# A change to a kernel

A Trainium2 kernel in raw Bass. Each change is traced through the code before it is run; then its result is given, and at the end why.

## The inputs

From the reference program:

~~~python
D_MODEL = 1024
BATCH = 1
SEQ = 1024
DEPTH = 1
HYENA_WIDTH = D_MODEL // 2
ATTN_WIDTH = D_MODEL - HYENA_WIDTH
ATTN_HEAD_DIM = 64
ATTN_HEADS = ATTN_WIDTH // (2 * ATTN_HEAD_DIM)
IN_WIDTH = 3 * HYENA_WIDTH + 3 * ATTN_WIDTH
FILTER_EMB_DIM = 33
FILTER_ORDER = 64
FILTER_TARGET = 1e-2
FILTER_FAST_DECAY_PCT = 0.3
FILTER_SLOW_DECAY_PCT = 1.5
D_FF = 4 * D_MODEL
ROPE_THETA = 10000.0
Q_BLOCK = 128
NORM_EPS = 1e-6
SUBLN_EPS = 1e-5
F32 = jnp.float32
_first_inputs = first_inputs
_narrow_inputs = first_inputs
BRANCH_WIDTH = D_MODEL // 4
N_BRANCHES = 3
SB_HEADS = 4
SB_HEAD_DIM = BRANCH_WIDTH // SB_HEADS
SB_BLOCK = 128
HGRN_HEADS = 4
HGRN_HEAD_DIM = BRANCH_WIDTH // HGRN_HEADS
HGRN_EXP_CLIP = 60.0
GLA_HEADS = 4
GLA_VALUE_DIM = BRANCH_WIDTH // GLA_HEADS
GLA_KEY_DIM = GLA_VALUE_DIM // 2
GLA_KEY_WIDTH = GLA_HEADS * GLA_KEY_DIM
GLA_GATE_RANK = 16
GLA_TAU = 16.0
CHUNK = 64
NORM_EPS_2 = 1e-5
DEEPNORM_ALPHA = (2 * DEPTH) ** 0.25
HEAD_DIM = 64
def setup_inputs(seed=0):
    out = dict(first_inputs(seed))
    for name, value in second_inputs(seed + 1).items():
        if name != "x":
            out[name + "_2"] = value
    for name, value in third_inputs(seed + 2).items():
        if name != "x":
            out[name + "_3"] = value
    return out
def setup_inputs(seed=0):
    import zlib
    import numpy as np
    out = dict(_drawn_inputs(seed))
    spreads = {}
    factors = {'lam_k2': 8.0, 'gla_gate_b_2': 5.481}
    for name, (base, spread) in spreads.items():
        noise = np.random.default_rng([zlib.crc32(name.encode()), seed]).standard_normal(out[name].shape)
        drawn = base * np.exp(spread * noise) if base else spread * noise
        out[name] = jnp.asarray(drawn.astype(out[name].dtype))
    for name, factor in factors.items():
        out[name] = (out[name] * factor).astype(out[name].dtype)
    return out
~~~

## The kernel

This version passes the check below. Parts that the changes do not touch are left out, as marked.

~~~python
import math
from contextlib import ExitStack
import numpy as np
import concourse.bass as bass
from concourse import mybir
P = 128
T = 1024
HT = 512
D = 1024
KD = D // P
F32 = mybir.dt.float32
ALU = mybir.AluOpType
ACT = mybir.ActivationFunctionType
AX = mybir.AxisListType
class Stage:
# ... lines 16 to 28 left out
    def sem(self, name):
        self.sems.append(self.nc.alloc_semaphore(f"{self.name}_{name}"))
        return self.sems[-1]
class Chain:
    def __init__(self, eng, sem):
        self.eng, self.sem, self.done, self.base, self.n = eng, sem, 0, 0, 0
    def step(self, ins):
        self.n += 1
        ins.then_inc(self.sem, 1)
        self.eng.wait_ge(self.sem, self.base + self.n)
    def loop(self, i, per):
        self.base, self.n = self.done + i * per, 0
    def looped(self, times, per):
        assert self.n == per, (self.n, per)
        self.done += times * per
        self.base, self.n = self.done, 0
# ... lines 45 to 55 left out
def project(nc, name, act, KT, w, J, KC, dst=None, out=None, epilogue="copy",
            norm=None, feed=None, also=None):
# ... lines 58 to 60 left out
    with Stage(nc, name) as r:
        W = [r.sb(f"w{s}", [P, KC * P + extra]) for s in range(2)]
# ... lines 63 to 75 left out
        own = r.sem("dve_own")
# ... lines 77 to 80 left out
        if norm is not None:
# ... lines 82 to 85 left out
            gained, sq_ready, sq_used, var_ready, rstd_ready, act_own = (
# ... lines 87 to 103 left out
        with nc.Block() as block:
# ... lines 105 to 152 left out
            def _(dve):
# ... lines 154 to 164 left out
                def take(i, u):
                    dve.wait_ge(chunks, (i * 2 + u + 1) * NCH + 2)
                    if epilogue == "copy" and out is not None:
                        dve.wait_ge(ev_free[u], i * 16 + 16)
                        if norm is None:
                            ins = nc.vector.tensor_copy(ev[u][:, :], acc[u][:, :])
                        else:
                            ins = nc.vector.tensor_tensor(ev[u][:, :], acc[u][:, :], rstd[:, :], ALU.mult)
# ... lines 173 to 248 left out
def normalise(nc, name, src, dst, ones, gain, eps, add_to=None, beta=None):
    with Stage(nc, name) as r:
# ... lines 251 to 257 left out
        own, act_own = r.sem("dve_own"), r.sem("act_own")
# ... lines 259 to 311 left out
def head_norm(nc, name, src, dsts, heads_ones, width, gain, eps, scale=1.0, gate=None, gate_kind=None,
# ... lines 313 to 315 left out
    with Stage(nc, name) as r:
        X, G, A = ([r.sb(f"{n}{s}", [P, T]) for s in range(3)] for n in "xga")
# ... lines 318 to 330 left out
        with nc.Block() as block:
# ... lines 332 to 382 left out
            def _(dve):
                ch = Chain(dve, own)
                for j in range(N):
                    ins = nc.vector.tensor_scalar(scaled_gain[:, j:j + 1], gain[j], scales[j], None, ALU.mult)
# ... lines 387 to 395 left out
                def finish(j):
# ... lines 397 to 402 left out
                    ins = nc.vector.scalar_tensor_tensor(x, x, scaled_gain[:, j:j + 1], rstd[j % 2][:, :],
                                                         ALU.mult, ALU.mult)
                    if beta is not None:
                        ch.step(ins)
                        ins = nc.vector.tensor_scalar(x, x, beta[j], None, ALU.add)
# ... lines 408 to 436 left out
HW = 512
HC = HW // P
FO = 64
# ... lines 440 to 450 left out
    jobs = [("norm", 0)]
# ... lines 452 to 454 left out
def first_projection(nc, xT, gain, ones, ident, w, attn_rows, taps, x0_rows, g_rows, g_nat, zT, w1, w2, w3, w4, cols,
                     decay, sum_f, dif_f):
    jobs = first_jobs()
    ring_order = [job for job in jobs if job[0] != "tile"]
    ring_no = {job: n for n, job in enumerate(ring_order)}
    with Stage(nc, "first") as r:
# ... lines 461 to 463 left out
        W = [r.sb(f"w{s}", [P, KD * P]) for s in range(2)]
        ev = [r.sb(f"ev{s}", [P, T]) for s in range(2)]
        raw, x1 = r.sb("raw", [P, T]), r.sb("x1", [P, T])
# ... lines 467 to 470 left out
        C, dec, bw = r.sb("cols", [FO, 4]), r.sb("dec", [P, KD, HW]), r.sb("bw", [P, HW])
        acc = [r.ps(f"acc{s}", [P, T]) for s in range(2)]
        ring = [r.ps(f"ring{s}", [P, KD, P]) for s in range(2)]
# ... lines 474 to 481 left out
        made = r.sem("ring_made")
        freed = [r.sem(f"ring_freed{s}") for s in range(2)]
        arg_ready, h_ready, own, act_own = (r.sem(n) for n in ("arg_ready", "h_ready", "dve_own", "act_own"))
        def flat(job):
            return ring[ring_no[job] % 2][:, :, :].rearrange("p c t -> p (c t)")
        def await_made(eng, job):
            eng.wait_ge(made, ring_no[job] + 1)
        with nc.Block() as block:
# ... lines 490 to 502 left out
            def _(pe):
                for job in jobs:
# ... lines 505 to 544 left out
                    else:
                        pe.wait_ge(g_ready, m + 1)
                        by_parity = g[m % 2][:, :].rearrange("p (m e) -> p e m", e=2)
# ... lines 548 to 552 left out
            def _(act):
# ... lines 554 to 560 left out
                for job in jobs:
# ... lines 562 to 565 left out
                    elif what == "turn":
                        await_made(act, job)
                        nc.scalar.activation(g_nat[:, :, m * P:(m + 1) * P], ring[ring_no[job] % 2][:, :, :], ACT.Copy)\
                          .then_inc(freed[ring_no[job] % 2], 1)
            @block.vector
            def _(dve):
                ch = Chain(dve, own)
# ... lines 573 to 576 left out
                nc.vector.tensor_scalar(sq[0][:, :], flat(("norm", 0)), 1.0 / D, EPS, ALU.mult, ALU.add)\
# ... lines 578 to 580 left out
                dve.sem_inc(freed[0], 1)
                def convolve(dst, a, c):
                    t = taps_sb[:, a * HC + c, :]
                    ch.step(nc.vector.tensor_scalar(dst[:, :], raw[:, :], t[:, 1:2], t[:, 3:4], ALU.mult, ALU.add))
                    ch.step(nc.vector.scalar_tensor_tensor(dst[:, 1:T], raw[:, 0:T - 1], t[:, 0:1], dst[:, 1:T],
                                                           ALU.mult, ALU.add))
                    return nc.vector.scalar_tensor_tensor(dst[:, 0:T - 1], raw[:, 1:T], t[:, 2:3], dst[:, 0:T - 1],
                                                          ALU.mult, ALU.add)
                for job in jobs:
                    what, m = job
                    if what == "tile":
                        dve.wait_ge(tile_done, m + 1)
                        if m < 12:
                            c, a = divmod(m, 3)
                            if m == 0:
                                dve.wait_ge(params_in, 16 * 8)
                            ch.step(nc.vector.tensor_tensor(raw[:, :], acc[m % 2][:, :], rstd[:, :], ALU.mult))
# ... lines 598 to 605 left out
                            else:
                                if c >= 2:
                                    dve.wait_ge(g_sent[c % 2], 16 * (c // 2))
                                    dve.wait_ge(made, ring_no[("turn", c - 2)] + 1)
# ... lines 610 to 620 left out
                    elif what == "layer":
                        await_made(dve, job)
                        a, q = arg[:, :], turns[:, :]
                        ch.step(nc.vector.tensor_scalar(a, flat(job)[0:FO, :], C[:, m:m + 1], C[:, 3:4], ALU.add, ALU.mult))
                        dve.sem_inc(freed[ring_no[job] % 2], 1)
# ... lines 626 to 631 left out
                    elif what == "filters":
                        await_made(dve, job)
# ... lines 634 to 636 left out
                        dve.sem_inc(freed[ring_no[job] % 2], 1)
                        ch.step(nc.vector.tensor_tensor(dif_f[:, m, :], sum_f[:, m, :], bw[:, :], ALU.subtract))
                        ch.step(nc.vector.tensor_tensor(sum_f[:, m, :], sum_f[:, m, :], bw[:, :], ALU.add))
            @block.gpsimd
            def _(pool):
                for m in range(24):
                    if m < 12:
                        c, a = divmod(m, 3)
# ... lines 645 to 650 left out
                    else:
                        pool.wait_ge(ev_ready, m - 11)
                        pool.dma_start(attn_rows[m - 12], ev[m % 2][:, :]).then_inc(ev_sent[m % 2], 16)
                for s in range(2):
                    pool.wait_ge(x0_sent[s], 16 * 2)
# ... lines 656 to 715 stand in the diff
    with Stage(nc, "ca") as r:
        SP = r.sb("spec", [P, 2 * KD, HW])
        W = [r.sb(f"w{s}", [P, 4, FT * P]) for s in range(2)]
        raw = [r.sb(f"raw{s}", [P, HW]) for s in range(2)]
        SG, FL, tmp = r.sb("signal", [P, 2, 2, HW]), r.sb("filter", [P, 2, 2, HW]), r.sb("tmp", [P, 4, HW])
        Q, K_ = ([r.sb(f"{n}{s}", [P, T]) for s in range(2)] for n in "qk")
        Xr, C, S_ = r.sb("xr", [P, T]), r.sb("cos", [P, T]), r.sb("sin", [P, T])
        VT = r.sb("vt", [P, T])
        V = [r.sb(f"v{s}", [P, KD, P]) for s in range(2)]
        Pr = [[r.sb(f"p{c}{s}", [P, T]) for s in range(2)] for c in range(2)]
        PT = r.sb("pt", [P, KD, P])
        Y = [r.sb(f"y{s}", [P, T]) for s in range(2)]
        sq, rstd, fix = r.sb("sq", [P, T]), r.sb("rstd", [P, T]), r.sb("fix", [P, T])
        st = r.sb("st", [P, 2, 8])
        bcol, scaled_gain, neg_lam = r.sb("bias", [P, HC]), r.sb("gain", [P, 4]), r.sb("neg_lam", [P, 1])
# ... lines 731 to 733 left out
        ring = [r.ps(f"ring{s}", [P, HT]) for s in range(2)]
        inverse = (sum_f, dif_f)
        xg = [w[:, :, :].rearrange("p a c -> p (a c)") for w in W]
        t1 = tmp[:, :, :].rearrange("p a c -> p (a c)")[:, 0:T]
        conv_out = [x[:, :, :, :].rearrange("p a b c -> p (a b c)")[:, 0:T] for x in (SG, FL)]
        once_in = r.sem("once_in")
        w_in, xg_in = ([r.sem(f"{n}_in{s}") for s in range(2)] for n in ("w", "xg"))
        inv_in = [r.sem(f"inv_in{odd}") for odd in range(2)]
# ... lines 742 to 761 stand in the diff
                half = HD // 2
                def load_rope(h, which):
                    n = 2 * h + which
                    rows, x = ((q_rows, Q), (k_rows, K_))[which]
                    if h >= 2:
                        sp.wait_ge(scored[0], 8 * (h - 1))
                        sp.wait_ge(scored[1], 8 * (h - 1))
                    if n:
                        sp.wait_ge(roped, n)
                    sp.dma_start(x[h % 2][:, :], rows[h]).then_inc(rope_in, 16)
                    for e in range(4):
                        sp.dma_start(Xr[e * half:(e + 1) * half, :], rows[h][(e ^ 1) * half:((e ^ 1) + 1) * half, :])\
                          .then_inc(rope_in, 16)
                def load_wave(f):
                    if f >= 2:
                        await_made(sp, ("even", f - 2, 3))
                    sp.dma_start(W[f % 2][:, :, :], fwd[f]).then_inc(w_in[f % 2], 16)
                def load_inverse(odd):
                    await_made(sp, ("even", FT - 1, 2 + odd))
                    sp.dma_start(inverse[odd][:, :, :], inv[:, odd * KD:(odd + 1) * KD, :]).then_inc(inv_in[odd], 16)
                def load_xg(c):
                    if c < 2:
                        await_made(sp, ("even", FT - 2 + c, 3))
                    else:
                        sp.wait_ge(conv_ready, c - 1)
                    sp.dma_start(xg[c % 2][:, 0:T], x0_rows[c]).then_inc(xg_in[c % 2], 16)
                    sp.dma_start(xg[c % 2][:, T:2 * T], g_rows[c]).then_inc(xg_in[c % 2], 16)
                load_wave(0)
                for dst, x in ((C[:, :], cos), (S_[:, :], sin), (bcol[:, :], bias),
                               (L[:, :, :], lam4.rearrange("(a n) d -> a n d", a=1).broadcast_to([P, 4, HD]))):
                    sp.dma_start(dst, x).then_inc(once_in, 16)
                load_rope(0, 0)
# ... lines 794 to 808 stand in the diff
                            sp.wait_ge(turned, turn_no[("values", h, 1)] + 1)
                            sp.dma_start(VT[:, :], v_rows[h + 1]).then_inc(v_in, 16)
# ... lines 811 to 822 stand in the diff
                        _, f, q = job
                        odd = int(what == "odd")
                        if q == 0 and odd:
                            pe.wait_ge(w_in[f % 2], 16 * (f // 2 + 1))
                        x = (g_nat, g_nat, sum_f, dif_f)[q]
                        for k in range(FT):
                            mm = nc.tensor.matmul(bank(job), W[f % 2][:, q % 2 * 2 + odd, k * P:(k + 1) * P],
# ... lines 830 to 842 stand in the diff
                        nc.tensor.matmul(bank(job), ones[:, :], sq[:, half * HT:(half + 1) * HT], start=True, stop=True)\
                          .then_inc(made, 1)
                    elif what == "values":
                        _, h, b = job
                        pe.wait_ge(v_in, 16 * (h + 1))
# ... lines 848 to 851 left out
                    elif what == "scores":
                        _, h, i = job
                        no = 8 * h + i
                        if i == 0:
                            pe.wait_ge(roped, 2 * h + 2)
                        for c in range(2):
                            pe.wait_ge(exp_done[c], no)
                        for half in range(2):
                            cs = slice(half * HT, (half + 1) * HT)
                            for c in range(2):
                                e = slice(c * HD, (c + 1) * HD)
                                mm = nc.tensor.matmul(S[c][:, cs], Q[h % 2][e, i * P:(i + 1) * P], K_[h % 2][e, cs],
# ... lines 864 to 866 left out
                    elif what == "turn":
# ... lines 868 to 875 left out
                    elif what == "out":
                        _, h, i = job
                        no = 8 * h + i
                        pe.wait_ge(turn_kept, turn_no[("turn", h, i, 1)] + 1)
# ... lines 880 to 882 left out
                        mm.then_inc(o_made, 1)
            @block.scalar
            def _(act):
                ach = Chain(act, act_own)
                act.wait_ge(dots_ready, 1)
# ... lines 888 to 895 stand in the diff
                        nc.scalar.activation(raw[q % 2][:, :], bank(job), ACT.Copy).then_inc(raw_ready, 1)
                        act.wait_ge(raw_ready, 4 * f + q + 1)
                        act.sem_inc(free(job), 1)
                    elif what == "exps":
                        _, h, i = job
                        no = 8 * h + i
                        for c in range(2):
                            act.wait_ge(maxed[c], no + 1)
                            if no >= 2:
                                _, hb, ib = "turn", *divmod(no - 2, 8)
                                act.wait_ge(turned, turn_no[("turn", hb, ib, 1)] + 1)
                            nc.scalar.activation(Pr[c][no % 2][:, :], S[c][:, :], ACT.Exp, bias=st[:, no % 2, c:c + 1],
                                                 scale=scale, accum_out=st[:, no % 2, 2 + c:3 + c]).then_inc(exp_done[c], 1)
                    elif what == "values":
# ... lines 910 to 914 left out
                    elif what == "turn":
# ... lines 916 to 919 left out
                    elif what == "square":
                        h = job[1]
                        act.wait_ge(o_kept, 8 * (h + 1))
                        if h:
                            act.wait_ge(y_ready, h)
                        nc.scalar.activation(sq[:, :], Y[h % 2][:, :], ACT.Square).then_inc(squared, 1)
                    elif what == "finish":
# ... lines 927 to 930 left out
            def _(dve):
                ch = Chain(dve, own)
                dve.wait_ge(once_in, 16 * 4)
                ch.step(nc.vector.tensor_tensor(pr[:, :, :], L[:, 0:4:2, :], L[:, 1:4:2, :], ALU.mult))
                nc.vector.tensor_reduce(dots[:, :], pr[:, :, :], AX.X, ALU.add).then_inc(dots_ready, 1)
                ch.step(nc.vector.tensor_scalar(scaled_gain[:, :], gain[:, :], 1.0 - lam_init, None, ALU.mult))
                dve.wait_ge(lam_exp, 1)
                ch.step(nc.vector.tensor_tensor(neg_lam[:, :], dots[:, 1:2], dots[:, 0:1], ALU.subtract))
# ... lines 939 to 1003 stand in the diff
                        for c in range(2):
                            dve.wait_ge(scored[c], no + 1)
                            m = st[:, no % 2, c:c + 1]
                            ch.step(nc.vector.tensor_reduce(m, S[c][:, :], AX.X, ALU.max))
                            nc.vector.tensor_scalar(m, m, -scale, None, ALU.mult).then_inc(maxed[c], 1)
                    elif what == "weigh":
                        _, h, i = job
                        no = 8 * h + i
                        for c in range(2):
                            dve.wait_ge(exp_done[c], no + 1)
                        s, p0, p1 = no % 2, Pr[0][no % 2][:, :], Pr[1][no % 2][:, :]
                        ch.step(nc.vector.reciprocal(st[:, s, 4:6], st[:, s, 2:4]))
# ... lines 1016 to 1022 stand in the diff
                        if i == 0 and h >= 2:
                            dve.wait_ge(y_sent[h % 2], 16 * (h // 2))
                        nc.vector.tensor_copy(Y[h % 2][:, i * P:(i + 1) * P], O[:, :]).then_inc(o_kept, 1)
                    elif what == "norm":
                        _, h, half = job
                        await_made(dve, job)
                        nc.vector.tensor_scalar(sq[:, half * HT:(half + 1) * HT], bank(job), 1.0 / P, EPS2, ALU.mult, ALU.add)\
                          .then_inc(var_ready, 1)
                        dve.wait_ge(var_ready, 2 * h + half + 1)
                        dve.sem_inc(free(job), 1)
                    elif what == "finish":
                        h = job[1]
                        dve.wait_ge(rstd_ready, h + 1)
                        newton(nc, ch, rstd[:, :], sq[:, :], fix[:, :])
                        y = Y[h % 2][:, :]
                        nc.vector.scalar_tensor_tensor(y, y, scaled_gain[:, h:h + 1], rstd[:, :], ALU.mult, ALU.mult)\
                          .then_inc(y_ready, 1)
# ... lines 1040 to 1057 stand in the diff
    sc = HD ** -0.5
    assert math.frexp(sc)[0] == 0.5
    with Stage(nc, "stick") as r:
        Q, K_, VT, G, SG, Y = ([r.sb(f"{n}{s}", [P if n == "vt" else HD, T]) for s in range(2)]
                               for n in ("q", "k", "vt", "g", "sg", "y"))
        V = [r.sb(f"v{s}", [P, KD, HD]) for s in range(2)]
# ... lines 1064 to 1070 left out
        names = ("padded", "v_turned", "v_ready", "sig_ready", "silu_ready", "q_scaled", "stored", "dve_own",
                 "act_own", "pool_own", "z_ready", "exp_ready", "log_ready", "sp_ready", "lb_ready", "run_ready", "tail_ready", "logw_ready",
                 "w_ready", "pv_done", "y_ready")
        (padded, v_turned, v_ready, sig_ready, silu_ready, q_scaled, stored, dve_own, act_own, pool_own, z_ready, exp_ready, log_ready,
         sp_ready, lb_ready, run_ready, tail_ready, logw_ready, w_ready, pv_done, y_ready) = (r.sem(n) for n in names)
# ... lines 1076 to 1089 left out
        with nc.Block() as block:
            @block.sync
            def _(sp):
                def fetch(h, s):
                    for dst, src in ((Q, q), (K_, k), (VT, v), (G, gate)):
                        sp.dma_start(dst[s][0:HD, :], src[h]).then_inc(loaded[s], 16)
                def send(h, s):
                    sp.wait_ge(y_ready, y_done(h, 1))
                    sp.dma_start(y[h], Y[s][:, :]).then_inc(stored, 16)
# ... lines 1099 to 1109 left out
            def _(pe):
# ... lines 1111 to 1113 left out
                with pe.Fori(0, H // 2) as i:
                    def score(h, s, n):
                        g, b = todo[n]
                        z, q_ = Z[n % 3], Q[s][:, g * HT:(g + 1) * HT]
                        keys = K_[s][:, b * P:(b + 1) * P]
# ... lines 1119 to 1139 left out
                    def values(h, s, n):
                        g, b = todo[n]
                        pe.wait_ge(w_ready, done(h, n))
                        if first(n):
                            pe.wait_ge(y_ready, y_done(h, g) - 1)
# ... lines 1145 to 1204 left out
            def _(dve):
# ... lines 1206 to 1209 left out
                for s in range(2):
                    nc.vector.memset(first_w[s][:, :], 0.0)
                    ins = nc.vector.memset(VT[s][HD:P, :], 0.0)
                ins.then_inc(padded, 1)
                with dve.Fori(0, H // 2) as i:
# ... lines 1215 to 1223 left out
                    def sum_up(h, n):
# ... lines 1225 to 1228 left out
                        if e > a:
                            ins = nc.vector.tensor_copy(run[n % 3][:, a:e], s_[:, a:e])
                        if e < HT:
                            dve.wait_ge(run_ready, done(h, n - 1))
                            ins = nc.vector.tensor_tensor(run[n % 3][:, e:], run[(n - 1) % 3][:, e:], s_[:, e:], ALU.add)
# ... lines 1234 to 1240 left out
                    def finish(h, s, g):
# ... lines 1242 to 1274 left out
    jobs = [("pre", 2, 0)]
# ... lines 1276 to 1278 left out
        jobs += [("values", u, j) for j in tiles]
# ... lines 1280 to 1285 left out
def recurrences(nc, z_rows, q_rows, lb_logits, cr, w2, gb, cq, ck, v_rows, y_rows, masks, ident, act_in, w, out):
    CH, NC_ = P, T // P
    jobs = lin_jobs()
# ... lines 1289 to 1294 left out
    with Stage(nc, "lin") as r:
        Kt, Qt, cum = ([r.sb(f"{n}{u}", [P, T]) for u in range(3)] for n in ("k", "q", "cum"))
        tmp = [r.sb(f"tmp{s}", [P, T]) for s in range(4)]
        D, X = tmp[0:2], tmp[2:4]
# ... lines 1299 to 1301 left out
        VT = [r.sb(f"vt{s}", [P, T]) for s in range(2)]
# ... lines 1303 to 1306 left out
        M = r.sb("masks", [P, 6, P])
        lo, so, lb, nlb = (r.sb(n, [P, 2]) for n in ("lo", "so", "lb", "nlb"))
        R_, W2, GB = r.sb("r", [16, T]), r.sb("w2", [16, P]), r.sb("gb", [P, 1])
        W = [r.sb(f"w{s}", [P, KD * P]) for s in range(2)]
        ev = [r.sb(f"ev{s}", [P, T]) for s in range(2)]
        yo = [r.sb(f"yo{s}", [P, T]) for s in range(2)]
        ring = [r.ps(f"ring{s}", [P, NC_, P]) for s in range(3)]
# ... lines 1314 to 1319 left out
        made = r.sem("jobs_made")
        freed = [r.sem(f"ring_freed{s}") for s in range(3)]
        half_done, half_taken = r.sem("half_done"), r.sem("half_taken")
        ev_sent = [r.sem(f"ev_sent{s}") for s in range(2)]
        y_sent = [r.sem(f"y_sent{s}") for s in range(2)]
        dve_own, act_own, pool_own = r.sem("dve_own"), r.sem("act_own"), r.sem("pool_own")
# ... lines 1326 to 1347 left out
        def await_made(eng, job):
            eng.wait_ge(made, at[job] + 1)
# ... lines 1350 to 1363 left out
        with nc.Block() as block:
# ... lines 1365 to 1379 left out
                    if job[0] == "values" and tile_no(*job[1:]) < 2:
# ... lines 1381 to 1398 left out
            def _(pe):
                done = 0
                def gate_quarters(until):
                    nonlocal done
                    while done < until:
                        half, part = divmod(done, 2)
# ... lines 1405 to 1416 left out
                def scores(job, x, y, u, j):
# ... lines 1418 to 1506 left out
            def _(act):
# ... lines 1508 to 1552 left out
                for n, job in enumerate(jobs):
# ... lines 1554 to 1566 left out
                    if what == "values":
# ... lines 1568 to 1571 left out
                        for h in range(2):
                            e = slice(h * HD, (h + 1) * HD)
                            ins = nc.scalar.activation(v[:, :, 2 * j + h, e], buf(job)[:, :, e], ACT.Copy)
# ... lines 1575 to 1582 left out
                    if what in (6, 7):
# ... lines 1584 to 1588 left out
                        for lo_ in range(0, P, b):
                            rows, cs = slice(lo_, lo_ + b // 2), slice(lo_ + b // 2, lo_ + b)
                            ins = nc.scalar.activation(a_view(u, j, rows, cs), score_view(job, rows, cs), ACT.Copy)
# ... lines 1592 to 1603 left out
            def _(dve):
# ... lines 1605 to 1655 left out
                def keep(n, job):
# ... lines 1657 to 1697 left out
def merge(nc, branches, w_up, gates, dst):
    with Stage(nc, "merge") as r:
        Y = r.sb("y", [P, 6, T])
        W = [r.sb(f"w{s}", [P, 3, 2 * P]) for s in range(2)]
        G = [r.sb(f"g{s}", [P, 3, T]) for s in range(2)]
        sig = r.sb("sig", [P, 3, T])
        t1, t2 = r.sb("t1", [P, T]), r.sb("t2", [P, T])
        acc = [r.ps(f"acc{n}", [P, T]) for n in range(3)]
        y_in, used, taken, sig_ready, own = (r.sem(n) for n in ("y_in", "used_and_2", "taken", "sig_ready", "own"))
# ... lines 1707 to 1763 left out
        own = r.sem("own")
# ... lines 1765 to 1775 left out
        loaded, own, act_own, x_ready, log_ready, c_ready, stored = (
            r.sem(n) for n in ("loaded", "own", "act_own", "x_ready", "log_ready", "c_ready", "stored"))
# ... lines 1778 to 1811 left out
def rwkv_inputs(nc, proj, loras, params, mu_lora, chunk_starts, heads_ones, out, act_in, w, more):
    COLS = ("mu_r", "mu_k", "mu_v", "w0", "a0", "k_k", "k_a", "r_k")
    with Stage(nc, "rwin") as r:
# ... lines 1815 to 1819 left out
        R, K_, V, Dd, E, C, LW, A, KK, SQ, Tm = (r.sb(n, [P, T]) for n in names)
# ... lines 1821 to 1825 left out
        W = [r.sb(f"w{s}", [P, KD * P]) for s in range(2)]
# ... lines 1827 to 1830 left out
        half_done, half_taken, gate_ready, pool_own = (
            r.sem(n) for n in ("half_done_and_4", "half_taken_and_2", "gate_ready", "pool_own"))
        col = {n: PR[:, i:i + 1] for i, n in enumerate(COLS)}
        once, mixed, squashed, loaded, own, act_own = (
            r.sem(n) for n in ("once", "lora_mixed", "lora_squashed", "loaded", "own", "act_own"))
# ... lines 1836 to 2031 left out
    jobs = [("values", h // 2, b) for b in range(2)] if h % 2 == 0 else []
# ... lines 2033 to 2044 left out
    jobs, taken = b[:FIRST], FIRST
    for n, job in enumerate(a):
# ... lines 2047 to 2051 left out
def rwkv_and_fox(nc, src, q, k, v, masks_in, wide_in, causal_in, ident, wkv, fox):
    NP = RH // 2
    RW_NAMES = [name for step in RWKV_STEPS for name in step]
    MASKED = ("md", "nd", "mo", "mak")
    jobs = mix_jobs()
# ... lines 2057 to 2063 left out
    with Stage(nc, "mix") as r:
        still = ("at", "bt", "kt", "bh", "kh", "v")
# ... lines 2066 to 2079 left out
        Q, K_ = ([r.sb(f"{n}{s}", [HD + 2, T]) for s in range(2)] for n in "qk")
        VT = r.sb("vt", [P, T])
        V = [r.sb(f"v{s}", [P, KD, P]) for s in range(2)]
        Pr = [r.sb(f"p{s}", [P, T]) for s in range(2)]
        PT = r.sb("pt", [P, KD, P])
        Y = [r.sb(f"y{s}", [P, T]) for s in range(2)]
        st = r.sb("st", [P, 2, 4])
        bank = [r.ps(f"bank{n}", [P, NP, P]) for n in range(4)]
        S, TP, O = r.ps("s", [P, T]), r.ps("tp", [P, 4, P]), r.ps("o", [P, HT])
        made = {n: r.sem("made_" + n) for n in RW_NAMES}
        kept = {n: r.sem("kept_" + n) for n in (*RW_NAMES, "md", "nd", "p1", "x")}
        consts_in, zeroed, decay_ready = (r.sem(n) for n in ("consts_in", "zeroed", "decay_ready"))
        y_sent = [r.sem(f"y_sent{s}") for s in range(2)]
# ... lines 2093 to 2096 left out
        v_in, scored, maxed, exp_done, weighed, turned, turn_kept, o_made, o_kept, own = (
            r.sem(n) for n in ("v_in", "scored", "maxed", "exp_done", "weighed", "turned", "turn_kept", "o_made",
                               "o_kept", "own"))
# ... lines 2100 to 2479 left out
    FT = KD // 2
# ... lines 2481 to 2575 left out
def build(nc, a, c, outT):
    def scratch(name, shape):
        return nc.dram_tensor(name, shape, F32, kind="Internal").ap()
# ... lines 2579 to 2588 left out
    with Stage(nc, "main") as m:
# ... lines 2590 to 2596 left out
        t1, ty, hyena = tile_rows(proj1), tile_rows(y1), tile_rows(hyena1)
# ... lines 2598 to 2606 left out
        with Stage(nc, "stream") as stream:
            X = stream.sb("x", [P, KD, T])
            with Stage(nc, "out1") as q:
                Y, M = q.sb("y", [P, KD, T]), q.sb("m", [P, KD, T])
# ... lines 2611 to 2693 left out
    for which, group in enumerate((laid, consts)):
# ... lines 2695 to 2702 left out
~~~

## The check

Each version is built for the chip and then run in the instruction-level simulator with its race detector on. The run must end, and the outputs must be finite and agree with the reference within bounds. A version can fail by a data race, a semaphore race, a deadlock, NaN or inf, wrong values, a read of memory that it has not written, or a refusal by the build. The simulator fills memory that was never written with NaN and refuses most reads of bytes that still belong to an earlier tile.

## Change 1, to the kernel above

~~~diff
--- before.py
+++ after.py
@@ -656,60 +656,76 @@
                     pool.wait_ge(g_sent[s], 16 * 2)
                     pool.wait_ge(ev_sent[s], 16 * 6)
 HD = 64
-CA_COST = {"odd": 3.4, "even": 3.4, "blend": 0.0, "back": 6.9, "values": 0.5, "scores": 2.0, "turn": 0.5, "out": 1.8,
-           "norm": 0.9}
-CA_LEAD = 8
-def wave_jobs():
-    jobs = []
+CA_LEAD = 6
+def wave_units():
+    units = []
     for f in range(KD // 2):
         for q in range(4):
-            jobs += [("odd", f, q), ("even", f, q)]
+            units += [(("odd", f, q), [("stash", f, q)]), (("even", f, q), [("combine", f, q)])]
             if q == 2:
-                jobs.append(("blend", f, 0))
-        jobs += [("blend", f, n) for n in range(1, 4)]
-    return jobs + [("back", c, odd) for c in range(HC) for odd in range(2)]
-def diff_jobs():
-    jobs = []
-    for h in range(4):
-        jobs += [("rope", h, 0), ("rope", h, 1)] if h == 0 else []
-        jobs += [("values", h, 0), ("values", h, 1), ("scores", h, 0), ("exps", h, 0)]
-        for i in range(8):
-            jobs.append(("weigh", h, i))
-            if i < 7:
-                jobs.append(("scores", h, i + 1))
-            jobs += [("turn", h, i, 0), ("turn", h, i, 1)]
-            if i < 7:
-                jobs.append(("exps", h, i + 1))
-            jobs.append(("out", h, i))
-            if h and i == 0:
-                jobs.append(("square", h - 1))
-            if h and i == 1:
-                jobs += [("norm", h - 1, 0), ("norm", h - 1, 1)]
-            if h and i == 2:
-                jobs.append(("finish", h - 1))
-            if h < 3 and i in (4, 5):
-                jobs.append(("rope", h + 1, i - 4))
-    return jobs + [("square", 3), ("norm", 3, 0), ("norm", 3, 1), ("finish", 3)]
+                units[-1][1].append(("blend", f, 0))
+        units[-1][1].extend(("blend", f, n) for n in range(1, 4))
+    for c in range(HC):
+        for odd in range(2):
+            units += [(("back", c, odd, 0), []), (("back", c, odd, 1), [("restore", c, odd)])]
+    return units
 def conv_attend_jobs():
-    a, b = wave_jobs(), diff_jobs()
-    cost_a, cost_b = (sum(CA_COST.get(job[0], 0.0) for job in x) for x in (a, b))
-    jobs, a = a[:CA_LEAD], a[CA_LEAD:]
-    done_a, done_b = sum(CA_COST[job[0]] for job in jobs), 0.0
-    while a or b:
-        if b and (not a or done_b / cost_b <= done_a / cost_a):
-            jobs.append(b.pop(0))
-            done_b += CA_COST.get(jobs[-1][0], 0.0)
-        else:
-            jobs.append(a.pop(0))
-            done_a += CA_COST[jobs[-1][0]]
-    return jobs
+    units = wave_units()
+    jobs, behind, used = [], [], 0
+    def unit():
+        nonlocal used, behind
+        jobs.extend(behind)
+        behind = []
+        if used < len(units):
+            job, behind = units[used]
+            jobs.append(job)
+            used += 1
+    def settle():
+        nonlocal behind
+        if used and units[used - 1][0][0] == "back" and units[used - 1][0][3] == 0:
+            unit()
+        jobs.extend(behind)
+        behind = []
+    jobs += [("rope", 0, 0), ("rope", 0, 1)]
+    for _ in range(CA_LEAD):
+        unit()
+    jobs += [("values", 0, 0), ("values", 0, 1), ("scores", 0, 0), ("exps", 0, 0)]
+    unit()
+    for n in range(32):
+        h, i = divmod(n, 8)
+        jobs.append(("weigh", h, i))
+        if n + 1 < 32:
+            jobs.append(("scores", *divmod(n + 1, 8)))
+        if n:
+            jobs.append(("keep", *divmod(n - 1, 8)))
+        unit()
+        jobs += [("turn", h, i, 0), ("turn", h, i, 1)]
+        if n + 1 < 32:
+            jobs.append(("exps", *divmod(n + 1, 8)))
+        if h < 3 and i in (3, 4):
+            jobs.append(("rope", h + 1, i - 3))
+        if used < CA_LEAD + 1 + (n + 1) * (len(units) - CA_LEAD - 1) // 32:
+            unit()
+        jobs.append(("out", h, i))
+        if h < 3 and i == 7:
+            jobs += [("values", h + 1, 0), ("values", h + 1, 1)]
+        if h and i == 1:
+            jobs.append(("square", h - 1))
+        if h and i == 2:
+            settle()
+            jobs += [("norm", h - 1, 0), ("norm", h - 1, 1)]
+        if h and i == 3:
+            jobs.append(("finish", h - 1))
+    while used < len(units) or behind:
+        unit()
+    return jobs + [("keep", 3, 7), ("square", 3), ("norm", 3, 0), ("norm", 3, 1), ("finish", 3)]
 def conv_and_attend(nc, fwd, inv, g_nat, sum_f, dif_f, bias, x0_rows, g_rows, q_rows, k_rows, v_rows, cos, sin, lam4,
                     lam_init, gain, ident, ones, y_rows):
     jobs = conv_attend_jobs()
     FT = KD // 2
-    WAVE = ("odd", "even", "back")
-    ring_order = [job for job in jobs if job[0] in (*WAVE, "norm")]
-    ring_no = {job: n for n, job in enumerate(ring_order)}
+    WAVE = ("odd", "even")
+    ring_order = [job for job in jobs if job[0] in (*WAVE, "norm") or job[0] == "back" and job[3] == 0]
+    ring_no = {job[:3]: n for n, job in enumerate(ring_order)}
     turn_order = [job for job in jobs if job[0] in ("values", "turn")]
     turn_no = {job: n for n, job in enumerate(turn_order)}
     scale = HD ** -0.5
@@ -742,20 +758,21 @@
         rope_in, roped, v_in = r.sem("rope_in"), r.sem("roped"), r.sem("v_in")
         made = r.sem("ring_made")
         freed = [r.sem(f"ring_freed{s}") for s in range(2)]
-        raw_ready, combined, spec_ready, conv_ready = (
-            r.sem(n) for n in ("raw_ready", "combined", "spec_ready", "conv_ready"))
+        raw_ready, combined, blended, conv_ready = (
+            r.sem(n) for n in ("raw_ready", "combined", "blended", "conv_ready"))
         conv_sent, y_sent = ([r.sem(f"{n}_sent{s}") for s in range(2)] for n in ("conv", "y"))
         scored, maxed, exp_done = ([r.sem(f"{n}{c}") for c in range(2)] for n in ("scored", "maxed", "exp_done"))
         weighed, turned, turn_kept, o_made, o_kept = (
             r.sem(n) for n in ("weighed", "turned", "turn_kept", "o_made", "o_kept"))
         squared, var_ready, rstd_ready, y_ready = (r.sem(n) for n in ("squared", "var_ready", "rstd_ready", "y_ready"))
-        dots_ready, lam_exp, own, act_own = (r.sem(n) for n in ("dots_ready", "lam_exp", "dve_own", "act_own"))
+        dots_ready, lam_exp, own, act_own, pool_own = (
+            r.sem(n) for n in ("dots_ready", "lam_exp", "dve_own", "act_own", "pool_own"))
         def bank(job):
-            return ring[ring_no[job] % 2][:, :]
+            return ring[ring_no[job[:3]] % 2][:, :]
         def await_made(eng, job):
-            eng.wait_ge(made, ring_no[job] + 1)
+            eng.wait_ge(made, ring_no[job[:3]] + 1)
         def free(job):
-            return freed[ring_no[job] % 2]
+            return freed[ring_no[job[:3]] % 2]
         with nc.Block() as block:
             @block.sync
             def _(sp):
@@ -794,15 +811,25 @@
                 sp.dma_start(VT[:, :], v_rows[0]).then_inc(v_in, 16)
                 load_wave(1)
                 load_rope(0, 1)
+                def store_conv(c):
+                    sp.wait_ge(conv_ready, c + 1)
+                    sp.dma_start(y_rows[c], conv_out[c % 2]).then_inc(conv_sent[c % 2], 16)
+                def store_head(h):
+                    sp.wait_ge(y_ready, h + 1)
+                    sp.dma_start(y_rows[4 + h], Y[h % 2][:, :]).then_inc(y_sent[h % 2], 16)
                 for job in jobs:
-                    if job[0] == "even" and job[2] == 3 and job[1] + 2 < FT:
+                    if job[0] == "combine" and job[2] == 3 and job[1] + 2 < FT:
                         load_wave(job[1] + 2)
-                    if job[0] == "even" and job[1] == FT - 1 and job[2] >= 2:
+                    if job[0] == "combine" and job[1] == FT - 1 and job[2] >= 2:
                         load_inverse(job[2] - 2)
-                    if job[0] == "even" and job[1] >= FT - 2 and job[2] == 3:
+                    if job[0] == "combine" and job[1] >= FT - 2 and job[2] == 3:
                         load_xg(job[1] - FT + 2)
-                    if job[0] == "back" and job[2] == 1 and job[1] + 2 < HC:
-                        load_xg(job[1] + 2)
+                    if job[0] == "restore" and job[2] == 1:
+                        store_conv(job[1])
+                        if job[1] + 2 < HC:
+                            load_xg(job[1] + 2)
+                    if job[0] == "finish" and job[1] < 3:
+                        store_head(job[1])
                     if job[0] == "out" and job[1] < 3:
                         h, i = job[1], job[2]
                         if i == 0:
@@ -811,12 +838,16 @@
                             load_rope(h + 1, 0)
                         if i == 4:
                             load_rope(h + 1, 1)
+                store_head(3)
+                for s in range(2):
+                    sp.wait_ge(conv_sent[s], 32)
+                    sp.wait_ge(y_sent[s], 32)
             @block.tensor
             def _(pe):
                 for job in jobs:
                     what = job[0]
-                    if what in (*WAVE, "norm"):
-                        n = ring_no[job]
+                    if what in (*WAVE, "norm") or what == "back" and job[3] == 0:
+                        n = ring_no[job[:3]]
                         if n >= 2:
                             pe.wait_ge(freed[n % 2], n // 2)
                     if what in ("odd", "even"):
@@ -830,13 +861,14 @@
                                                   x[:, odd * FT + k, :], start=k == 0, stop=k == FT - 1)
                         mm.then_inc(made, 1)
                     elif what == "back":
-                        _, c, odd = job
+                        _, c, odd, part = job
                         pe.wait_ge(inv_in[odd], 16)
-                        pe.wait_ge(spec_ready, FT)
-                        for k in range(KD):
+                        pe.wait_ge(blended, 4 * FT)
+                        for k in range(4 * part, 4 * part + 4):
                             mm = nc.tensor.matmul(bank(job), SP[:, odd * KD + k, c * P:(c + 1) * P], inverse[odd][:, k, :],
                                                   start=k == 0, stop=k == KD - 1)
-                        mm.then_inc(made, 1)
+                        if part:
+                            mm.then_inc(made, 1)
                     elif what == "norm":
                         _, h, half = job
                         pe.wait_ge(squared, h + 1)
@@ -888,8 +920,9 @@
                 nc.scalar.activation(dots[:, :], dots[:, :], ACT.Exp).then_inc(lam_exp, 1)
                 for job in jobs:
                     what = job[0]
-                    if what == "odd":
+                    if what == "stash":
                         _, f, q = job
+                        job = ("odd", f, q)
                         await_made(act, job)
                         if 4 * f + q >= 2:
                             act.wait_ge(combined, 4 * f + q - 1)
@@ -939,65 +972,39 @@
                 ch.step(nc.vector.tensor_scalar(neg_lam[:, :], neg_lam[:, :], -lam_init, None, ALU.add))
                 def tt(dst, a, b, op):
                     return nc.vector.tensor_tensor(dst, a, b, op)
-                def wave(job):
-                    what = job[0]
-                    if what == "even":
-                        _, f, q = job
-                        await_made(dve, job)
-                        dve.wait_ge(raw_ready, 4 * f + q + 1)
-                        dst = (SG, SG, FL, FL)[q]
-                        tt(dst[:, 0, q % 2, :], bank(job), raw[q % 2][:, :], ALU.add)
-                        tt(dst[:, 1, q % 2, :], bank(job), raw[q % 2][:, :], ALU.subtract).then_inc(combined, 1)
-                        dve.wait_ge(combined, 4 * f + q + 1)
-                        dve.sem_inc(free(job), 1)
-                    elif what == "blend":
-                        _, f, n = job
-                        for s in range(2):
-                            re, im = tmp[:, s, :], tmp[:, 2 + s, :]
-                            c, d, h, e = SG[:, s, 0, :], SG[:, s, 1, :], FL[:, s, 0, :], FL[:, s, 1, :]
-                            if n == 0:
-                                tt(re, h, c, ALU.mult)
-                                ins = tt(im, h, d, ALU.mult)
-                            elif n == 1:
-                                tt(d, e, d, ALU.mult)
-                                ins = tt(c, e, c, ALU.mult)
-                            elif n == 2:
-                                tt(re, re, d, ALU.subtract)
-                                ins = tt(im, im, c, ALU.add)
-                            else:
-                                op = (ALU.add, ALU.subtract)[s]
-                                tt(SP[:, s * KD + 2 * f, :], tmp[:, 0, :], tmp[:, 1, :], op)
-                                ins = tt(SP[:, s * KD + 2 * f + 1, :], tmp[:, 2, :], tmp[:, 3, :], op)
-                        ch.step(ins)
-                        if n == 3:
-                            dve.sem_inc(spec_ready, 1)
-                    else:
-                        _, c, odd = job
-                        by_parity = t1.rearrange("p (m e) -> p e m", e=2)
-                        if odd == 0:
-                            dve.wait_ge(xg_in[c % 2], 32 * (c // 2 + 1))
-                            ch.step(nc.vector.tensor_scalar(t1, xg[c % 2][:, T:2 * T], bcol[:, c:c + 1], None, ALU.mult))
-                        await_made(dve, job)
-                        ch.step(nc.vector.scalar_tensor_tensor(by_parity[:, odd, :], bank(job), 1.0 / T, by_parity[:, odd, :],
-                                                               ALU.mult, ALU.add))
-                        dve.sem_inc(free(job), 1)
-                        if odd:
-                            if c >= 2:
-                                dve.wait_ge(conv_sent[c % 2], 16 * (c // 2))
-                            tt(conv_out[c % 2], t1, xg[c % 2][:, 0:T], ALU.mult).then_inc(conv_ready, 1)
-                            dve.wait_ge(conv_ready, c + 1)
+                def combine(f, q):
+                    job, dst = ("even", f, q), (SG, SG, FL, FL)[q]
+                    await_made(dve, job)
+                    dve.wait_ge(raw_ready, 4 * f + q + 1)
+                    if f:
+                        dve.wait_ge(blended, 4 * (f - 1) + (3 if q < 2 else 2))
+                    tt(dst[:, 0, q % 2, :], bank(job), raw[q % 2][:, :], ALU.add)
+                    tt(dst[:, 1, q % 2, :], bank(job), raw[q % 2][:, :], ALU.subtract).then_inc(combined, 1)
+                    dve.wait_ge(combined, 4 * f + q + 1)
+                    dve.sem_inc(free(job), 1)
+                def restore(c, odd):
+                    job = ("back", c, odd)
+                    by_parity = t1.rearrange("p (m e) -> p e m", e=2)
+                    if odd == 0:
+                        dve.wait_ge(xg_in[c % 2], 32 * (c // 2 + 1))
+                        if c == 0:
+                            dve.wait_ge(blended, 4 * FT)
+                        ch.step(nc.vector.tensor_scalar(t1, xg[c % 2][:, T:2 * T], bcol[:, c:c + 1], None, ALU.mult))
+                    await_made(dve, job)
+                    ch.step(nc.vector.scalar_tensor_tensor(by_parity[:, odd, :], bank(job), 1.0 / T, by_parity[:, odd, :],
+                                                           ALU.mult, ALU.add))
+                    dve.sem_inc(free(job), 1)
+                    if odd:
+                        if c >= 2:
+                            dve.wait_ge(conv_sent[c % 2], 16 * (c // 2))
+                        tt(conv_out[c % 2], t1, xg[c % 2][:, 0:T], ALU.mult).then_inc(conv_ready, 1)
+                        dve.wait_ge(conv_ready, c + 1)
                 for job in jobs:
                     what = job[0]
-                    if what in ("even", "blend", "back"):
-                        wave(job)
-                    elif what == "rope":
-                        _, h, which = job
-                        x, n = (Q, K_)[which][h % 2][:, :], 2 * h + which
-                        dve.wait_ge(rope_in, 80 * (n + 1))
-                        tt(x, x, C[:, :], ALU.mult)
-                        ch.step(tt(Xr[:, :], Xr[:, :], S_[:, :], ALU.mult))
-                        tt(x, x, Xr[:, :], ALU.add).then_inc(roped, 1)
-                        dve.wait_ge(roped, n + 1)
+                    if what == "combine":
+                        combine(*job[1:])
+                    elif what == "restore":
+                        restore(*job[1:])
                     elif what == "scores":
                         _, h, i = job
                         no = 8 * h + i
@@ -1016,7 +1023,7 @@
                         ch.step(nc.vector.tensor_scalar(st[:, s, 5:6], st[:, s, 5:6], neg_lam[:, 0:1], None, ALU.mult))
                         ch.step(nc.vector.tensor_scalar(p1, p1, st[:, s, 5:6], None, ALU.mult))
                         nc.vector.scalar_tensor_tensor(p0, p0, st[:, s, 4:5], p1, ALU.mult, ALU.add).then_inc(weighed, 1)
-                    elif what == "out":
+                    elif what == "keep":
                         _, h, i = job
                         no = 8 * h + i
                         dve.wait_ge(o_made, no + 1)
@@ -1040,18 +1047,40 @@
                         dve.wait_ge(y_ready, h + 1)
             @block.gpsimd
             def _(pool):
+                ch = Chain(pool, pool_own)
+                def tt(dst, a, b, op):
+                    return nc.gpsimd.tensor_tensor(dst, a, b, op)
+                pool.wait_ge(once_in, 16 * 4)
                 for job in jobs:
-                    if job[0] == "back" and job[2] == 1:
-                        c = job[1]
-                        pool.wait_ge(conv_ready, c + 1)
-                        pool.dma_start(y_rows[c], conv_out[c % 2]).then_inc(conv_sent[c % 2], 16)
-                    elif job[0] == "finish":
-                        h = job[1]
-                        pool.wait_ge(y_ready, h + 1)
-                        pool.dma_start(y_rows[4 + h], Y[h % 2][:, :]).then_inc(y_sent[h % 2], 16)
-                for s in range(2):
-                    pool.wait_ge(conv_sent[s], 32)
-                    pool.wait_ge(y_sent[s], 32)
+                    if job[0] == "rope":
+                        _, h, which = job
+                        x, n = (Q, K_)[which][h % 2][:, :], 2 * h + which
+                        pool.wait_ge(rope_in, 80 * (n + 1))
+                        tt(x, x, C[:, :], ALU.mult)
+                        ch.step(tt(Xr[:, :], Xr[:, :], S_[:, :], ALU.mult))
+                        tt(x, x, Xr[:, :], ALU.add).then_inc(roped, 1)
+                        pool.wait_ge(roped, n + 1)
+                    elif job[0] == "blend":
+                        _, f, n = job
+                        pool.wait_ge(combined, 4 * f + (3 if n == 0 else 4))
+                        for s in range(2):
+                            re, im = tmp[:, s, :], tmp[:, 2 + s, :]
+                            c, d, h, e = SG[:, s, 0, :], SG[:, s, 1, :], FL[:, s, 0, :], FL[:, s, 1, :]
+                            if n == 0:
+                                tt(re, h, c, ALU.mult)
+                                ins = tt(im, h, d, ALU.mult)
+                            elif n == 1:
+                                tt(d, e, d, ALU.mult)
+                                ins = tt(c, e, c, ALU.mult)
+                            elif n == 2:
+                                tt(re, re, d, ALU.subtract)
+                                ins = tt(im, im, c, ALU.add)
+                            else:
+                                op = (ALU.add, ALU.subtract)[s]
+                                tt(SP[:, s * KD + 2 * f, :], tmp[:, 0, :], tmp[:, 1, :], op)
+                                ins = tt(SP[:, s * KD + 2 * f + 1, :], tmp[:, 2, :], tmp[:, 3, :], op)
+                        ins.then_inc(blended, 1)
+                        pool.wait_ge(blended, 4 * f + n + 1)
 def stick_breaking(nc, q, k, v, gate, y, H, ident, later, ones, before):
     todo = [(g, b) for g in range(2) for b in range(4 * g + 3, -1, -1)]
     NB = len(todo)
~~~

### Trace

1. Hunks in order.
- Job builder: `wave_jobs`/`diff_jobs` become `wave_units` plus a hand schedule. "even" splits into a PE job and "combine", "odd" gains "stash", "out" gains "keep", and "back" splits into parts 0 and 1 plus "restore".
- `ring_no` keys become `job[:3]`; only back part 0 enters `ring_order`.
- Semaphores: `spec_ready` goes, `blended` and `pool_own` come.
- SP: gains `store_conv`, `store_head` and the final waits; triggers move to "combine"/"restore".
- PE: back runs 4 matmuls per part and waits `blended` 16.
- ACT: stash, on the bank of its odd job.
- DVE: combine and restore; loses rope and blend; "keep" copies O.
- Pool: loses its stores, gains rope and blend on Q, K_, Xr, tmp, SG, FL, SP.

2. Unit count. Each f gives 8 units, so FT = 4 gives 32; back gives 4·2·2 = 16; total 48. The lead takes 6, then 1, then one per n plus extras while `used < 7 + (n+1)*41//32`; at n = 31 the bound is 48. The tail loop `while used < len(units) or behind` flushes the last restore. Every unit and every follower is emitted once.

3. Does the split back group disturb `made` order? Part 0 takes ring number n, and `made` rises only at part 1. Another ring job issued in between would shift the counts. The next unit after part 0 is always part 1, and norms come only after `settle()`, which runs another unit if the last was part 0. At the end all units precede the norms. Accumulation uses `start=k == 0`, `stop=k == KD - 1` over k = 0..3, then 4..7, in one bank; matmuls in between go to other tiles' banks. Counts agree.

4. Ring release. Job n waits `freed[n % 2]` ≥ n//2. First trip: odd(0,0) is n=0, even(0,0) n=1, odd(0,1) n=2 needing one release of bank 0 by stash(0,0), which is listed before even(0,0). even(0,1), n=3, needs combine(0,0), listed before it. Norms between an odd and its even, say n = 20 odd, 21 and 22 norms, 23 even, keep alternation, and `settle` has emitted stash first. Different engines increment one freed semaphore, but PE admits the next user of a bank only after the previous release, so the increments have a fixed order.

5. raw. stash idx = 4f+q waits `combined` ≥ idx−1, thus combine idx−2, the last reader of raw[q%2], has finished. combine waits `raw_ready` idx+1. Closed.

6. SG and FL now cross DVE and Pool. combine(1,0) waits `blended` ≥ 3, meaning blends 0, 1, 2 of f=0 are done; blend 2 is the last user of SG (`re - d`, `im + c`). combine(1,2) waits ≥ 2, and FL is last read by blend 1 (`e`). For f=3 the values are 11 and 10: right. Forward: blend(f,0) needs c, d (q=0,1) and h (q=2), with `combined` ≥ 4f+3; blends 1 to 3 wait 4f+4, covering e. combine(f,3) may run beside blend(f,0), but writes FL[:, :, 1] while the blend reads FL[:, s, 0].

7. Pool's own hazards. The Trainium skill's GPSIMD page warns that consecutive Pool instructions do not synchronise cores. Each blend ends with `ins.then_inc(blended, 1)` and `pool.wait_ge(blended, 4 * f + n + 1)`. Does that cover the three earlier tensor_tensors, which increment nothing? Each core runs its share in order, and all operands keep their partitions, so completion of the fourth on all eight cores includes the earlier shares. Inside a blend the outputs are independent: n=3 writes SP rows 2f, 2f+1, 8+2f, 9+2f from tmp finished in n=2. Rope: the Xr product is stepped, then the add reads x and Xr, and `roped` follows it.

8. Pool operands: all are fp32 SBUF tiles of 128 partitions starting at 0; no PSUM operand reaches Pool. `pool.wait_ge(once_in, 64)` covers C and S_. `pool_own` counts 1 to 8 by Chain, on one engine.

9. tmp, SP and conv_out. restore(0,0) waits `blended` ≥ 16 before writing t1 in tmp, and SG/FL as conv_out are written later on the same DVE queue. PE back waits 16 before reading SP. inverse overwrites sum_f after `made` of even(3,2), dif_f after even(3,3), the last readers. xg[0] loads after even(2,3), and W[0] has no load past f=2; xg[1] after even(3,3). Closed.

10. Can Pool and SP block each other? load_rope(h+1,0) is issued at SP's out(h,0), while Pool's rope(h+1,0) stands at i=3: earlier load. load_rope(h+1,1) is issued at out(h,4), but rope(h+1,1) is listed *before* out(h,4), with perhaps one unit between. SP needs to pass that unit's combine or restore without Pool. load_wave waits `made` of even(f,3), already listed; its release chain needs combine(f,2), which needs blends of f−1 listed earlier. A restore(c,1) there makes SP wait `conv_ready`; all 16 blends were listed several units before. load_rope's own waits are `roped` 2h+3 (rope(h+1,0), earlier in Pool order) and `scored` 8h (h ≥ 1). So SP reaches the load and Pool proceeds. First trip: load_rope(0,1) waits `roped` 1, which Pool gives after load_rope(0,0).

11. Rope against scores: scores(h+1,0) stands at (h,7), PE waits `roped` 2h+4, and ropes at i=3 and 4 precede. Q[(h+1)%2] was last read by head h−1, covered by `scored` 8h. Xr reload waits `roped` n, attached to its reader.

12. keep. keep(n−1) follows scores(n+1) and precedes out(n). PE's guard on O is in left-out lines 880–882; if it waits for the previous keep, the order is free of a cycle, since keep(n−1) precedes out(n). DVE waits `o_made` n for keep(n−1). square(h−1) at 8h+1 waits `o_kept` 8h; keep(h−1,7) stands at n=8h. keep(2,0) waits `y_sent[0]` 16; store_head(0) stands at finish(0), in (1,3). No cycle.

13. values(h+1) moves after exps(h+1,0), still after out(h,7) and before turn(h+1,0). `turn_no` is recomputed from the list, and exps indexes it. exps(n+1) writes Pr[c][(n+1)%2] after turn(n−1,1) has read it. ACT's guards on V and PT are left out, yet the relative order of out, values and turn is kept.

14. SP stores. store_conv(c) waits c+1 of `conv_ready`; restore(2,1) waits `conv_sent[0]` 16, issued at restore(0,1). load_xg(2) waits `conv_ready` 1. Final: two stores per semaphore, 32 each. store_head(3) is outside the loop because of `job[1] < 3`, so each head is stored once.

15. Weighing. No fault has been met. The riskiest new access is DVE's combine overwriting SG and FL while Pool blends in place; `dve.wait_ge(blended, 4 * (f - 1) + (3 if q < 2 else 2))` closes it. The tightest progress point, rope(h+1,1) ahead of its load, is closed by step 10. What remains is the unseen O, V and PT guards. The forecast is a pass.

Verdict before the run: it passes the check (chance of passing: 85 in 100).

### Result

The version passed the check.

## Why change 1 passed

A near version deadlocked:

~~~text
DeadlockException: Deadlock detected!
simulate(): machine quiescent with 6 timeline(s) still parked — deadlock:
  Core 0: PE waits for DVE, DVE waits for PE.
  The program has branches, so an instruction said to be still to come may never run.
  Core 0: PE is stuck at I-2322 (EventSemaphore, just before kernel.py:868): ca_ring_freed0 (Sem111) is 20 and must be >= 21. DVE I-3728 (EventSemaphore, just before kernel.py:1015) would add 1, but comes 3 instructions after I-3722, where DVE is stuck; 3 more instructions would add to it.
[cut]
~~~

From that version to this one:

~~~diff
--- before.py
+++ after.py
@@ -681,4 +681,10 @@
             jobs.append(job)
             used += 1
+    def settle():
+        nonlocal behind
+        if used and units[used - 1][0][0] == "back" and units[used - 1][0][3] == 0:
+            unit()
+        jobs.extend(behind)
+        behind = []
     jobs += [("rope", 0, 0), ("rope", 0, 1)]
     for _ in range(CA_LEAD):
@@ -707,4 +713,5 @@
             jobs.append(("square", h - 1))
         if h and i == 2:
+            settle()
             jobs += [("norm", h - 1, 0), ("norm", h - 1, 1)]
         if h and i == 3:
~~~

The easiest place to break was the norm pair of head 2, at n = 26. By then `used` is 7 + 27*41//32 = 41, and the forty-first unit is `("back", 2, 0, 0)`: an open accumulation whose `made` increment hangs on `if part:`. It holds ring number 40, and the norms take 41 and 42.

The near version lacks `settle()`, so part 1 and `restore(2, 0)` are listed after the norms. PE at norm 42 needs `freed[0]` ≥ 42//2 = 21. Ring numbers 0 to 38 on bank 0 give 20, and the twenty-first must come from `restore(2, 0)`, which DVE reaches only after the norms. This matches "is 20 and must be >= 21". DVE stands likely at norm 41's `await_made`, which needs 42, while `made` is 41: 40 earlier jobs plus norm 41. Each waits for the other.

Here `settle()` sees part 0 in `units[used - 1][0][3] == 0`, runs part 1, and flushes `restore(2, 0)` before the norms. `made` then follows ring order, and the bank is released first. The rule comes from the code (in-order job lists, counting semaphores); the message confirms it.

On a chip. No chip run of this version is shown, and a pass in the simulator leaves that open.

The trace in hindsight. The forecast was right. Step 3 decided it: it named an open back group with a ring job issued in between, and closed it with `settle()`. It saw shifted counts; the run shows the same disorder ending as a deadlock.

Step 10 weighs a case that does not arise, a `restore(c, 1)` between `rope(h+1, 1)` and `out(h, 4)`; its clause "all 16 blends were listed several units before" is true of any such restore, but not of that place in the list. The last three blends of f = 3 are flushed by the unit at n = 20, the iteration that lists `rope(3, 1)`. No unit stands between that rope and `out(2, 4)`: `used` is 33 and the bound is 33. So no restore falls there, and the conclusion holds.

Steps 12 and 13 rested on left-out guards for O, V and PT. The pass settles those doubts for the simulator only.

To carry over. When a schedule splits an accumulation into parts and delays bank releases, recount which unit is open wherever another user of the same ring is inserted. Where one semaphore counts the ring jobs, as `made` does here, its completion must be listed before that user for the count to follow ring order, and its release before the next user of the same bank where the releasing engine itself waits for that user, as DVE does at the norms.
